# A change to a kernel

A Trainium2 kernel in raw Bass. Each change is traced through the code before it is run; then its result is given, and at the end why.

## The inputs

From the reference program:

~~~python
D_MODEL = 1024
BATCH = 1
SEQ = 512
DEPTH = 2
GRID_W = 64
NA_HEADS = 4
NA_HEAD_DIM = 64
NA_KH = 8
NA_KW = 16
NA_QB = 16
MLA_HEADS = 4
MLA_Q_LORA = 256
MLA_KV_LORA = 128
MLA_NOPE = 64
MLA_ROPE = 32
MLA_V = 64
GQA_HEADS = 8
GQA_KV_HEADS = 2
GQA_HEAD_DIM = 64
N_BRANCHES = 3
FFN_HIDDEN = -(-8 * D_MODEL // (3 * 256)) * 256
Q_BLOCK = 128
ROPE_THETA = 10000.0
AXIAL_THETA = 10000.0
NORM_EPS = 1e-6
N_MOD = 6
DEPTH_2 = 1
CHUNK = 64
EPS = 1e-6
D_A = D_MODEL
CONV_A = 3
D_B = D_MODEL
LRU_HEADS = 16
LRU_BW = D_B // LRU_HEADS
CONV_B = 4
LRU_C = 8.0
D_C = D_MODEL
RWKV_HEAD = 64
RWKV_HEADS = D_C // RWKV_HEAD
R_W = 64
R_A = 64
R_V = 32
R_G = 128
LNX_EPS = RWKV_HEAD * 1e-5
D_FF = 4 * D_MODEL
N_BRANCH = 3
COLS_A = 3 * D_A
COLS_B = 2 * D_B
COLS_GATE = N_BRANCH * D_MODEL
COLS_C = 3 * D_C + R_W + R_A + R_G
N_IN = COLS_A + COLS_B + COLS_GATE + COLS_C
_drawn_inputs = setup_inputs
def setup_inputs(seed=0):
    out = dict(first_inputs(seed))
    for name, value in second_inputs(seed + 1).items():
        if name != "x":
            out[name + "_2"] = value
    return out
def setup_inputs(seed=0):
    import zlib
    import numpy as np
    out = dict(_drawn_inputs(seed))
    spreads = {}
    factors = {'norm_mix_g': 5.019,
     'na_rpb': 4.078,
     'mla_q_norm_g': 8.0,
     'mla_kv_norm_g': 7.279,
     'gqa_q_norm_g': 8.0,
     'gqa_k_norm_g': 8.0,
     'merge_b_2': 8.0,
     'lru_conv_b_2': 8.0,
     'lru_ba_2': 172.362,
     'lru_bi_2': 64.0,
     'rwkv_w2_2': 8.0,
     'rwkv_a0_2': 5.005,
     'rwkv_a2_2': 4.858,
     'rwkv_lnx_g_2': 4.56,
     'rwkv_lnx_b_2': 33.58}
    for name, (base, spread) in spreads.items():
        noise = np.random.default_rng([zlib.crc32(name.encode()), seed]).standard_normal(out[name].shape)
        drawn = base * np.exp(spread * noise) if base else spread * noise
        out[name] = __import__('jax').numpy.asarray(drawn.astype(out[name].dtype))
    for name, factor in factors.items():
        out[name] = (out[name] * factor).astype(out[name].dtype)
    return out
~~~

## The kernel

This version passes the check below. Parts that the changes do not touch are left out, as marked.

~~~python
from contextlib import ExitStack, contextmanager
import numpy as np
import concourse.bass as bass
from concourse import mybir
ALU = mybir.AluOpType
ACT = mybir.ActivationFunctionType
AX_X = mybir.AxisListType.X
F32 = mybir.dt.float32
F32R = mybir.dt.float32r
P = 128
S = 512
D = 1024
# ... lines 13 to 31 left out
NA, GQA, MLA, STEPS_ATT = 0, 8, 24, 32
# ... lines 33 to 73 left out
def fills(s):
    return (4, 3, 3) if s < GQA else (3, 2, 1) if s < MLA - 1 else (2, 1, 1) if s < MLA else (5, 3, 4)
def ends():
    out, at = [], []
    for s in range(STEPS_ATT):
        for n, count in enumerate(fills(s)):
            at += [(s, n == 0)] * count
    out = [[] for _ in range(STEPS_ATT)]
# ... lines 82 to 147 left out
def modulation():
    due, after, starts, done = {}, [], {}, 0
    fill = [sum(fills(s)) for s in range(STEPS_ATT)]
    for p in range(FIRST, len(PRODS)):
        for s in range(STEPS_ATT):
# ... lines 153 to 155 left out
    places = [(("step", s), 3 if s >= MLA else 1, starts[s] + G_MORE) for s in range(STEPS_ATT)]
# ... lines 157 to 164 left out
        after[n] = max(after[n], after[n - 1])
# ... lines 166 to 256 left out
def build(nc, x, c, weights, ada_b, vec1, rpb, vec2_in, vecx_in, tables1, out):
    dram_bias = nc.dram_tensor("bias_rows", (DEPTH * 4 * 15, 127), F32, kind="Internal")
    dram_copies = nc.dram_tensor("bias_copies", (DEPTH, GRID, BIAS_ROWS), F32, kind="Internal")
    with ExitStack() as ctx:
# ... lines 261 to 456 left out
        def _(act):
# ... lines 458 to 516 left out
            for l in range(DEPTH):
# ... lines 518 to 583 left out
                for s in range(STEPS_ATT + 1):
# ... lines 585 to 591 left out
                    if s == STEPS_ATT:
                        break
                    for h in range(2):
# ... lines 595 to 597 left out
                        scale = (1.0 if s < GQA else
                                 rq[:, (0, 12, 20, 28)[(s - GQA) // 4] + 2 * b + h:][:, 0:1] if s < MLA else rq[:, 8 + b:9 + b])
# ... lines 600 to 771 left out
        def _(pe):
# ... lines 773 to 858 left out
            for l in range(DEPTH):
# ... lines 860 to 869 left out
                def dense(first, end):
                    for p in range(first, end):
# ... lines 872 to 898 left out
                        else:
                            pe.wait_ge(ot_used, 32 * l + {"na": GQA, "gqa": MLA, "mla": STEPS_ATT}[kind])
# ... lines 901 to 907 left out
                        pe.wait_ge(p_copied, before)
                    for b in range(4):
                        mm = nc.tensor.transpose(ps[:, PT + j % 2, b * P:(b + 1) * P], pj[:, tile, b * P:(b + 1) * P], ident[:])
                    mm.then_inc(vt_turned, 1)
                def sum_tile(t):
                    q = Count(Q + KD + NORMS[t])
                    pe.wait_ge(root_ready, R + ROOT_OF[t])
                    pe.wait_ge(sq_ready, (q + 1).value())
                    src = sq[:, q.mod(2), :]
                    if t not in COMPACT:
                        MM(ps[:, SUM, :], (blk if t == 14 else ones)[:], src, start=True, stop=True).then_inc(sq_used, 1)
                        return
                    col, n = COMPACT[t]
                    if t == 6:
                        return
                    for b in range(4):
                        out, cols = ps[:, SUM, col + n * b:col + n * b + n], slice(b * P, (b + 1) * P)
                        if t == 7:
                            MM(out, sq[:, (q - 1).mod(2), cols], ones[:, 0:1], start=True, stop=False)
                            mm = MM(out, src[:, cols], ones[:, 0:1], start=False, stop=True)
                        else:
                            mm = MM(out, src[:, cols], blk[:, 0:P:64], start=True, stop=True)
                    mm.then_inc(sq_used, 2 if t == 7 else 1)
                def scores(s):
                    b = s % 4
                    if s == NA:
                        evacuated(pe, Count(PR + 4))
                        evacuated(pe, Count(PR + 5))
                    elif GQA <= s < MLA and b == 0:
                        pe.wait_ge(rope_ready, 5 * l + (s - GQA) // 4 + 2)
                    elif s >= MLA and b == 0:
                        pe.wait_ge(mla_ready, 2 * l + (s - MLA) // 4 + 1)
                        for h in range(4):
                            evacuated(pe, Count(PR + PIDX["k", h]))
                    for h in range(2):
                        u, rows = 64 * l + 2 * s + h, slice(64 * h, 64 * h + 64)
                        if s < GQA:
                            q, k = pj[rows, s // 4, b * P:(b + 1) * P], pj[rows, 2 + s // 4, :]
                        elif s < MLA:
                            q, k = pj[rows, 10 + (s - GQA) // 4, b * P:(b + 1) * P], pj[rows, 14, :]
                        else:
                            head = 2 * ((s - MLA) // 4) + h
                            q, k = pj[0:96, head, b * P:(b + 1) * P], pj[0:96, 4 + head, :]
                        pe.wait_ge(probs_ready, u - 1) if u > 1 else None
                        MM(ps[:, SC + h, :], q, k, start=True, stop=True).then_inc(scores_ready, 1)
                def turn_probs(s):
                    for h in range(2):
                        u = 64 * l + 2 * s + h
                        pe.wait_ge(probs_ready, u + 1)
                        pe.wait_ge(p_copied, u - 1) if u > 1 else None
                        if s in (0, 4, 20) or s == 1:
                            pe.wait_ge(vt_copied, 5 * l + {0: 2, 1: 2, 4: 3, 20: 5}[s])
                        for kb in range(4):
                            mm = nc.tensor.transpose(ps[:, PT + h, kb * P:(kb + 1) * P], prob[:, h, kb * P:(kb + 1) * P], ident[:])
                        mm.then_inc(p_turned, 1)
                def times_v(s):
                    if 32 * l + s:
                        pe.wait_ge(ot_used, 32 * l + s)
                    pe.wait_ge(p_copied, 64 * l + 2 * s + 2)
                    tile = s // 4 if s < GQA else 2 if s < MLA else (s - MLA) // 4
                    for kb in range(4):
                        for h in range(2):
                            mm = MM(ps[64 * h:64 * h + 64, OB, 0:P], vt[:, tile, kb, 64 * h:64 * h + 64], pT[:, h, kb, :],
                                    start=(kb == 0), stop=(kb == 3))
                    mm.then_inc(pv_done, 1)
                work_left = dense(2 if l else FIRST, P_OUT)
                def fill(n):
                    for _ in range(n):
                        next(work_left, None)
                if l:
                    pair_of_products((TI, TI + 1), H)
                    for p in range(2, FIRST):
                        fill(8)
                        if p < 4:
                            turn(p - 2)
                else:
                    first_products()
                    pe.wait_ge(s_in, 16 * 4)
                    for j in range(2):
                        evacuated(pe, Count(FIRST_BANKS.index(PT + j)))
# ... lines 988 to 999 stand in the diff
                    for j in TURN_AT.get(s, ()):
# ... lines 1001 to 1006 stand in the diff
                fill(3)
                for _ in work_left:
                    pass
                for u in range(KD):
                    slot, bank = need_tile(Count(TI + G_OUT + u)), claim(Count(PR + P_OUT + u))
                    for k in range(KD):
                        if u == KD - 1 and k == KD - 1:
                            first_sums(R + 5, 2 * l + 1)
                        if u == 0:
                            pe.wait_ge(mg_ready, KD * l + k + 2)
                        mm = three_passes(MM, ps[:, bank, :], weight(slot, 0, k * P), weight(slot, 1, k * P),
                                          mg[:, 0, k, :], mg[:, 1, k, :], k == 0, k == KD - 1)
                    mm.then_inc(tile_used, 1)
                last_sums(Count(Q + 16))
                keep_busy()
                pair_of_products((TI + G_GU, TI + G_GU + 1), H + KD)
                for u in range(2, 4):
                    product(Count(TI + G_GU + u), Count(PR + P_GU + u), h_hi, h_lo)
                pe.sem_inc(passed, 1)
                with pe.Fori(1, KF // 2) as i:
                    for u in range(4):
                        product(Count(TI + G_GU + u).at(i, 4), Count(PR + P_GU + u).at(i, 4), h_hi, h_lo)
                for u in range(KD):
                    bank = claim(Count(PR + P_DOWN + u))
                    for t in range(3):
                        if u == 0:
                            pe.wait_ge(act_ready, min(8 * t + 8, KF) + C_UNIT + KF * l)
                        slot = need_tile(Count(TI + G_DOWN + 3 * u + t))
                        for k in range(8 * t, min(8 * t + 8, KF)):
                            col = (k - 8 * t) * P
                            if u == KD - 1 and k == KF - 1:
                                first_sums(R_LAYER * (l + 1), 2 * (l + 1))
                                if l == DEPTH - 1:
                                    MM(ps[:, OB, :], ones[:], hf, start=True, stop=False)
                            mm = three_passes(MM, ps[:, bank, :], weight(slot, 0, col), weight(slot, 1, col),
                                              act_f[:, 0, k, :], act_f[:, 1, k, :], k == 0, k == KF - 1)
                        mm.then_inc(tile_used, 1)
            Q0, R0, H0 = 24 * DEPTH + KD, R_LAYER * DEPTH + 1, 2 * KD * DEPTH
            for j, bank in enumerate((SUM, OB)):
                pe.wait_ge(sq_ready, Q0 + KD)
                if j:
                    pe.wait_ge(gain_squared, KD)
                MM(ps[:, bank, :], ones[:], sq[:, j, :], start=False, stop=True).then_inc(sq_used, 1)
            keep_busy()
            pair_of_products((G_B2, G_B2 + 1), H0)
            def mix_dense():
                for p, (kind, m, _, slot, last) in enumerate(MIX):
                    t, signal = G_B2 + slot, tile_used if last else part_ready
                    if kind in ("w", "a", "g", "wa", "wi"):
                        lo_, hi_, col, src = {"w": (0, 64, 0, xaR), "a": (64, P, 0, xaR), "g": (0, P, 1, xgR),
                                              "wa": (0, P, 0, uR), "wi": (0, P, 1, uR)}[kind]
                        slot_, bank = need_tile(Count(t)), claim(Count(P_MIX + p))
                        if kind == "wa":
                            pe.wait_ge(u_ready, m + 1)
                        elif kind == "w" and m == 0:
                            pe.wait_ge(xin_ready, 2)
                        w = [wR[lo_:hi_, slot_, part, col * P:(col + 1) * P] for part in range(2)]
                        three_passes(MM, ps[:, bank, :], w[0], w[1], src[lo_:hi_, 0, :], src[lo_:hi_, 1, :], True, True
                                     ).then_inc(signal, 1)
                        yield
                    else:
                        yield from steps_of(t, P_MIX + p, range(KD), h_hi, h_lo, signal)
            mix_left, steps_taken = mix_dense(), [0]
            def fill(n):
                for _ in range(n):
                    next(mix_left, None)
                    steps_taken[0] += 1
            def mix_at():
                left, n = steps_taken[0], 0
                while n < len(MIX) and left >= MIX[n][2]:
                    left -= MIX[n][2]
                    n += 1
                return n
            def sum_tile(q, r):
                pe.wait_ge(root_ready, r)
                pe.wait_ge(sq_ready, q + 1)
                MM(ps[:, SUM, :], blk[:], sq[:, q % 2, :], start=True, stop=True).then_inc(sq_used, 1)
            def used(m, what):
                pe.wait_ge(mat_used, len(RW) * m + RW.index(what) + 1)
            def copied(m, what):
# ... lines 1087 to 1305 left out
        def _(dve):
# ... lines 1307 to 1424 left out
            for l in range(DEPTH):
# ... lines 1426 to 1507 left out
                    v.sync()
                def q_rope(h):
                    evacuated(dve, Count(PR + PIDX["q", h]))
                    q1 = pj[64:96, h, :]
                    dve.sem_inc(passed, 1)
                    v(V.stream_shuffle(hf[64:96, :], q1, HALF_SWAP))
                    v.sync()
                    v(V.tensor_tensor(hf[64:96, :], hf[64:96, :], tabm[64:96, 1, :], ALU.mult))
                    v(V.tensor_tensor(q1, q1, tabm[64:96, 0, :], ALU.mult))
                    v.sync()
                    ins = V.tensor_tensor(q1, q1, hf[64:96, :], ALU.add)
                    if h % 2:
                        ins.then_inc(mla_ready, 1)
                        dve.wait_ge(mla_ready, 2 * l + h // 2 + 1)
                    else:
                        v(ins)
                        v.sync()
                def between(s):
                    if s == 2:
                        gk_root()
                    elif s == 3:
                        ckv_root()
                    elif s == 4:
                        rope(10)
                    elif s == 6:
                        q_root(3, 0, 12, ((0, 8, 0.125), (8, 12, 96 ** -0.5)))
                    elif s == 9:
                        q_root(4, 12, 36, ((12, 36, 0.125),))
                    elif s in (8, 10, 11):
                        rope({8: 11, 10: 12, 11: 13}[s])
                    elif s in (13, 15, 17, 19):
                        q_rope((s - 13) // 2)
                def behind(s):
                    if s == 2:
                        rope(14)
                    elif s == 3:
                        latent(8, 7)
                    elif s == 4:
                        latent(6, 2)
                    elif s == 5:
                        latent(7, 3)
                    elif s == 6:
                        kr_rope()
                def maxima(s):
                    b = s % 4
                    for h in range(2):
                        u, src = 64 * l + 2 * s + h, ps[:, SC + h, :]
                        dve.wait_ge(scores_ready, u + 1)
                        if s < GQA:
                            bb = bias[:, 2 * (s // 4) + h, 6 - 2 * b:14 - 2 * b, :].rearrange("p j n -> p (j n)")
                            dve.sem_inc(passed, 1)
                            v(V.tensor_tensor_reduce(src, src, bb, 1.0, -3e38, ALU.add, ALU.max, accum_out=top[:, h:h + 1]))
                            v.sync()
                            V.tensor_scalar(nmax[:, h:h + 1], top[:, h:h + 1], -1.0, None, ALU.mult).then_inc(max_ready, 1)
                        else:
                            scale = (rq[:, (0, 12, 20, 28)[(s - GQA) // 4] + 2 * b + h:][:, 0:1] if s < MLA else rq[:, 8 + b:9 + b])
                            v(V.tensor_reduce(top[:, h:h + 1], src, AX_X, ALU.max, negate=True))
                            v.sync()
                            V.tensor_scalar(nmax[:, h:h + 1], top[:, h:h + 1], scale, None, ALU.mult).then_inc(max_ready, 1)
                def weights_of(s):
                    for h in range(2):
                        u = 64 * l + 2 * s + h
                        dve.wait_ge(exp_done, u + 1)
                        v(V.reciprocal(rinv[:, h:h + 1], rsum[:, h:h + 1]))
                        v.sync()
                        dve.wait_ge(p_turned, u - 1) if u > 1 else None
                        V.tensor_scalar(prob[:, h, :], ps[:, SC + h, :], rinv[:, h:h + 1], None, ALU.mult).then_inc(probs_ready, 1)
                def outputs(s):
                    tile = s // 4 if s < GQA else 4 + (s - GQA) // 4 if s < MLA else 2 + (s - MLA) // 4
                    if s == GQA + 12:
                        ended(PIDX["v", 1])
                    dve.wait_ge(pv_done, 32 * l + s + 1)
                    hi, lo = (oT[:, part, tile, (s % 4) * P:(s % 4 + 1) * P] for part in (0, 1))
                    v(V.tensor_copy(hi, ps[:, OB, 0:P]))
                    v.sync()
                    V.tensor_tensor(lo, ps[:, OB, 0:P], hi, ALU.subtract).then_inc(ot_used, 1)
                for s in range(STEPS_ATT):
                    maxima(s)
                    for p, early in ENDS[s]:
                        if early and PRODS[p][0] in GATE_OF:
# ... lines 1588 to 1601 stand in the diff
                        post(p)
                        if l == 0:
                            rows_done = modulate(rows_done, DUE["post", PRODS[p][1]])
                take_modulation(l, N_FIRST, NMOD * KD)
                take_gain(1, SC_F, V_FFN)
                for u in range(KD):
                    residual(Count(TI + G_OUT + u), Count(PR + P_OUT + u), u, G_M)
                    if u < KD - 1:
                        add_square(Count(Q + 16), u)
                for k in range(KD):
                    evacuated(dve, Count(PR + P_OUT + k))
                take_root(Count(R + 5))
                norm(H + KD, 1, SH_F)
                dve.wait_ge(h_ready, H + 2 * KD)
                for j in range(KF):
                    t, p, bank = Count(TI + G_GU + 2 * j), Count(PR + P_GU + 2 * j), ACC if j else PAIR
                    dve.wait_ge(up_tanh, j + 1 + KF * l)
                    V.scalar_tensor_tensor(tmp, tg[:, j % 2, :], 1.0, ps[:, bank, :], ALU.add, ALU.mult).then_inc(bank_free[0], 1)
                    evacuated(dve, p)
                    dve.wait_ge(tile_used, (t + 2).value())
                    V.scalar_tensor_tensor(hf, ps[:, bank + 1, :], 0.5, tmp, ALU.mult, ALU.mult).then_inc(bank_free[1], 1)
                    evacuated(dve, p + 1)
                    split(act_f[:, 0, j, :], act_f[:, 1, j, :], hf, act_ready)
                    dve.wait_ge(act_ready, j + 1 + C_UNIT + KF * l)
                    if l == 0:
                        rows_done = modulate(rows_done, DUE["gu", j])
                def square_gain(k):
                    evacuated(dve, Count(PR + P_DOWN + k))
                    V.scalar_tensor_tensor(sq[:, 1, :], xT[:, k, :], f1sq[:, k:k + 1], xT[:, k, :], ALU.mult, ALU.mult
                                           ).then_inc(gain_squared, 1)
                def add_both(k):
                    for j, sum_ in enumerate((tmp, hf)):
                        q = Q + 24 + 2 * k + j
                        if j:
                            dve.wait_ge(gain_squared, k + 1)
                        else:
                            dve.wait_ge(sq_ready, q + 1)
                        if k == 0:
                            V.tensor_copy(sum_, sq[:, j, :]).then_inc(sq_used, 1)
                        else:
                            dve.wait_ge(sq_used, q + C_UNIT - 1)
                            V.tensor_tensor(sum_, sq[:, j, :], sum_, ALU.add).then_inc(sq_used, 1)
                    dve.wait_ge(sq_used, Q + 24 + 2 * k + 2 + C_UNIT)
                    if k == KD - 2:
                        dve.sem_inc(acc_ready, 1)
                for u in range(KD):
                    residual(Count(TI + G_DOWN + 3 * u + 2), Count(PR + P_DOWN + u), u, G_F)
                    if l == DEPTH - 1:
                        square_gain(u)
                        if u < KD - 1:
                            add_both(u)
                    elif u < KD - 1:
                        add_square(Count(Q + 24), u)
                for k in range(KD):
                    evacuated(dve, Count(PR + P_DOWN + k))
            Q0, R0, H0 = 24 * DEPTH + KD, R_LAYER * DEPTH + 1, 2 * KD * DEPTH
            TT, TS, STT = V.tensor_tensor, V.tensor_scalar, V.scalar_tensor_tensor
            dve.sem_inc(m_done, 1)
            dve.sem_inc(mlp_ready, C_UNIT)
            v(V.tensor_tensor(gs[:, 0, :], vecx[:, X_N1:X_N1 + KD], vecx[:, X_F1:X_F1 + KD], ALU.mult))
            v(V.tensor_copy(gs[:, 1, :], vecx[:, X_N2:X_N2 + KD]))
            v(V.memset(lm[:, 0:KD], 0.0))
            v.sync()
            dve.wait_ge(root_ready, R0)
            norm(H0, 0, 0, rt)
            dve.wait_ge(root_ready, R0 + 1)
            first_root = mats["GK"][:].rearrange("p h a n -> p (h a n)")[:, 0:S]
            v(V.tensor_copy(first_root, rs))
            v.sync()
            dve.sem_inc(root_used, 1)
            dve.wait_ge(s_in2, 64)
            v(TS(half2[:], vec2[:], 0.5, None, ALU.mult))
            v(TS(omu[:], vec2[:, :, 0:3], -1.0, 1.0, ALU.mult, ALU.add))
            v(V.memset(shf[:, :, 0:3], 0.0))
            v(V.memset(dB[:, :, 0:1], 0.0))
            v.sync()
            dve.sem_inc(vec2_ready, 1)
            def shift(dst, j, mu, signal, count):
                v(TT(tmp, shf[:, j, 2:S + 2], shf[:, j, 3:S + 3], ALU.subtract))
                v.sync()
# ... lines 1682 to 2099 left out
~~~

## The check

Each version is built for the chip and then run in the instruction-level simulator with its race detector on. The run must end, and the outputs must be finite and agree with the reference within bounds. A version can fail by a data race, a semaphore race, a deadlock, NaN or inf, wrong values, a read of memory that it has not written, or a refusal by the build. The simulator fills memory that was never written with NaN and refuses most reads of bytes that still belong to an earlier tile. The race detector takes semaphore waits and drains, with what follows from them, as order. Queue order serves between TensorE's matmuls and transposes, except in the row-tile case below; on another engine it does not order a compute instruction's write after an earlier compute instruction's read, whatever the distance. It also counts as data races, when nothing orders them, two engines on one PSUM bank and 32-partition quadrant, reads included; two matmuls from different row tiles of one tiling mode into one bank and quadrant; and two Pool instructions in which different Q7 cores both read or both write the same 16 partitions, the cores being counted from each operand's start partition. A wait on an engine's compute instruction covers its earlier compute instructions. Most reads of SBUF or PSUM bytes last written under another tensor's name are refused, padding included.

## Change 1, to the kernel above

~~~diff
--- before.py
+++ after.py
@@ -988,12 +988,13 @@
                         turn(j)
                 for s in range(STEPS_ATT):
                     f1, f2, f3 = fills(s)
+                    if s > 1:
+                        times_v(s - 2)
                     scores(s)
                     if s:
                         turn_probs(s - 1)
                     fill(f1)
                     if s:
-                        times_v(s - 1)
                         for p, _ in ENDS[s - 1]:
                             if PRODS[p][0] == "in" and PRODS[p][1] in NORMS:
                                 sum_tile(PRODS[p][1])
@@ -1001,6 +1002,7 @@
                         turn(j)
                     fill(f2)
                     fill(f3)
+                times_v(STEPS_ATT - 2)
                 turn_probs(STEPS_ATT - 1)
                 fill(3)
                 times_v(STEPS_ATT - 1)
@@ -1588,14 +1590,15 @@
                             post(p)
                     between(s)
                     weights_of(s)
-                    if s:
-                        outputs(s - 1)
+                    if s > 1:
+                        outputs(s - 2)
                     behind(s)
                     if l == 0:
                         rows_done = modulate(rows_done, DUE["step", s])
                     for p, early in ENDS[s]:
                         if not early and PRODS[p][0] in GATE_OF:
                             post(p)
+                outputs(STEPS_ATT - 2)
                 outputs(STEPS_ATT - 1)
                 for p in range(MERGED, P_OUT):
                     if PRODS[p][0] in GATE_OF:
~~~

### Trace

1. Hunks in order.
 - PE, start of the step loop: `times_v(s - 2)` now comes before `scores(s)` when s > 1. It touches bank OB, pT, vt, ot_used, p_copied and pv_done. The old `times_v(s - 1)` after `fill(f1)` goes.
 - PE, after the loop: `times_v(STEPS_ATT - 2)` is added before `turn_probs(STEPS_ATT - 1)`.
 - DVE: `outputs(s - 2)` replaces `outputs(s - 1)` after `weights_of(s)`, and `outputs(STEPS_ATT - 2)` is added after the loop. It touches OB, oT, pv_done and ot_used.

2. Counts on OB. `times_v(t)` waits ot_used >= 32l+t, and `outputs(t)` waits pv_done >= 32l+t+1. Both sides still run t = 0, 1, ..., 31: t = 0 at s = 2, t = 29 at s = 31, then 30 and 31 in the tail. Each wait meets the matching increment, so OB alternates between PE and DVE. The Trainium skill's PSUM page counts two engines in one bank and quadrant as a collision; these semaphores keep them apart.

3. Is pT overwritten early? On PE, `times_v(s - 2)` precedes `turn_probs(s - 1)`. The pT copy of s-1 needs that later transpose. p_turned then follows the matmuls of s-2, which the skill's TensorE page says complete in program order. Whatever ACT waits for (lines left out), the copy comes after the reads of pT. In the tail, `times_v(30)` precedes `turn_probs(31)` likewise.

4. Does the step recurrence itself lock? At s = 2, `times_v(0)` in layer 0 has no ot_used wait, and p_copied >= 2 comes from `turn_probs(0)` in step 1. At s = 12, `times_v(10)` needs ot_used >= 10, from `outputs(9)` in DVE step 11. Before it, `weights_of(11)` needs scores(11) and p_turned through `turn_probs(10)`, both issued in PE step 11. No lock there.

5. Who else waits on ot_used? The dense stream: `pe.wait_ge(ot_used, 32 * l + {"na": GQA, "gqa": MLA, "mla": STEPS_ATT}[kind])`. A "gqa" product needs ot_used >= 32l+24, so `outputs(23)`, so `times_v(23)`. Formerly `times_v(23)` stood in PE step 24 after `fill(f1)`; now it stands at the head of step 25. If a gqa product begins inside step 24, PE blocks ahead of the matmul that releases it. When does it begin?

6. The PRODS list is left out, so the place comes from fills. Steps 0-7 give 10 each, 80; steps 8-22 give 6 each, 90; step 23 gives 4: 174 before step 24. Steps 24-31 give 5+3+4 = 12 each, 96.
 The work: a K=1024 product is 8 dense steps (`fill(8)` per product). If ten input projections follow FIRST, they take 80. Latent products q (4 of 2), k (4 of 1) and v (2 of 1) take 14. Eight na outputs of 2 steps with eight gates of 8 take 80. The sum is 174, exactly the budget before step 24; step 23's shortened (2, 1, 1) fits it.

7. A gqa output sums four oT tiles (outputs writes tiles 4-7), so gate plus gqa is 8+4 = 12, one pair per MLA step: f1+f2 = 8 for the gate, f3 = 4 for gqa. The first gqa product then starts at `fill(f3)` of step 24. The mla pairs fall after the loop, which agrees with DVE posting `range(MERGED, P_OUT)` there.

8. Layer 0, step 24 by hand. PE: `times_v(22)`, scores(24), turn_probs(23), 5 and 3 gate steps, then the gqa wait ot_used >= 24. DVE step 24: `weights_of(24)` can finish, and `outputs(22)` raises ot_used to 23. DVE's next ot_used increment, `outputs(23)`, is in step 25, behind `maxima(25)`, which needs scores(25) from PE. It also needs pv_done >= 24 from `times_v(23)`. PE issues both only after the blocked wait. The value stays 23 against 24: a cycle. In the earlier order, `times_v(23)` preceded `fill(f3)` and `outputs(23)` was in DVE step 24.

9. The na products meet the same hazard only if one begins in step 8, or ends early in step 9; the order there is left out. The mla wait for 32 must lie past `fill(3)`, since the older order also put `times_v(31)` after it.

10. Weighing: OB and pT remain ordered, and no operand is new. The fault is the consumer of ot_used in the dense stream, certain on every schedule if the product order follows the step counts. The forecast is a hang in layer 0 around step 24; the residual doubt is the unseen list.

Verdict before the run: it deadlocks (chance of passing: 8 in 100).

### Result

The version deadlocked.

~~~text
DeadlockException: Deadlock detected!
simulate(): machine quiescent with 9 timeline(s) still parked — deadlock:
  Core 0: PE waits for DVE, DVE waits for PE.
  The program has branches, so an instruction said to be still to come may never run.
  Core 0: PE is stuck at I-7737 (EventSemaphore, just before kernel.py:254): ot_used (Sem203) is 23 and must be >= 24. DVE I-21495 (TensorTensor, kernel.py:1585) would add 1, but comes 14 instructions after I-21470, where DVE is stuck; 40 more instructions would add to it.
  Core 0: DVE is stuck at I-21470 (TensorScalarPtr, kernel.py:1455): tile_used (Sem175) is 40 and must be >= 41. PE I-7749 (Matmult, kernel.py:256) would add 1, but comes 12 instructions after I-7737, where PE is stuck; 341 more instructions would add to it.
  Core 0: SP is stuck at I-223 (DMACopy, kernel.py:425): tile_ready (Sem174) is 44 and must be >= 45. PL I-1432 (TensorTensor, kernel.py:454) would add 1, but comes 1 instruction after I-1430, where PL is stuck; 425 more instructions would add to it.
  Core 0: ACT is stuck at I-4359 (EventSemaphore, just before kernel.py:591): p_turned (Sem194) is 48 and must be >= 49. PE I-7769 (Matmult, kernel.py:961) would add 1, but comes 28 instructions after I-7737, where PE is stuck; 79 more instructions would add to it.
  Core 0: PL is stuck at I-1430 (TensorCopy, kernel.py:450): til
~~~

## Trying a fix

Steps 5 and 8 found it: PE's I-7737 holds ot_used at 23, needing 24. One correction: DVE parks earlier, at I-21470, wanting tile_used 41 from I-7749, likely posting that gqa product. Step MLA must issue `times_v(23)` after `fill(f1)`, and `outputs(23)` before that post.

~~~diff
--- before.py
+++ after.py
@@ -989,5 +989,5 @@
                 for s in range(STEPS_ATT):
                     f1, f2, f3 = fills(s)
-                    if s > 1:
+                    if s > 1 and s != MLA + 1:
                         times_v(s - 2)
                     scores(s)
@@ -995,4 +995,6 @@
                         turn_probs(s - 1)
                     fill(f1)
+                    if s == MLA:
+                        times_v(s - 1)
                     if s:
                         for p, _ in ENDS[s - 1]:
@@ -1591,6 +1593,8 @@
                     between(s)
                     weights_of(s)
-                    if s > 1:
+                    if s > 1 and s != MLA + 1:
                         outputs(s - 2)
+                    if s == MLA:
+                        outputs(s - 1)
                     behind(s)
                     if l == 0:
~~~

In step 24 `outputs(22)` gives ot_used 23, `times_v(23)` runs, and `outputs(23)` gives 24 before the gqa wait and its post. Step 25 skips both calls, so each index still runs once, in order, and 24 resumes at step 26. Reads of pT still precede the next transposes. Layer 0 passed the na products and layer 1 repeats their fills. The untried tail and unseen waits remain the risk; a pass is expected. Chance of passing: 87 in 100.

The patched version passed the check.

The pass bears out the cause: with `times_v(23)` and `outputs(23)` back in step 24, the version ran through both layers and the tail (not run on a chip). The patch cures the cycle and keeps the deferral for every other index that change 1 moved; it gives up the added distance for index 23 alone. That the parked DVE line posts the gqa product rests on left-out code. No other printed place needs mending.

## Why change 1 failed

The rule is that an instruction may not wait in its engine's queue for a count that depends on a later instruction of the same queue. The dense stream's `pe.wait_ge(ot_used, ...)` breaks it, as the message shows. Before the change, `times_v(23)` stood ahead of that wait. The Trainium skill's page on debugging hangs lists unsatisfiable semaphore waits as a cause, so a chip would hang too (not run).

The trace in hindsight. Step 8 decided it, with the right values and place. Its cycle through `maxima(25)` holds; the message adds a nearer link that the step leaves out, DVE's wait on tile_used ahead of `maxima(25)`.

Steps 6 and 7 rest on the left-out PRODS list and guess its order and sizes. The failing run bears out that a gqa product starts in step 24, and the 12 instructions to the tile_used increment fit 4 steps of 3 passes. The exact 174 stays unconfirmed.

Step 9's "na" doubt did not stop layer 0 in the failing run, and the patched version got past it in both layers. Its "mla" inference was reached only there, and the tail with `fill(3)` ran without a lock.

To carry over. When a producer is moved a step later in a software-pipelined loop, check every other wait on its semaphore, such as a filler stream in the same engine's queue. A wait for the moved count that now stands ahead of anything the moved producer needs blocks the instruction that would release it.
